# Loading the two whole output-projection units straight into their buffer by DMA, and moving one weight split from the Scalar engine to the Vector engine

A Trainium2 kernel in raw Bass, reviewed for correctness before it was run.

## The reference

~~~python
import math
import jax, jax.numpy as jnp
from jax import lax
import numpy as np
D_MODEL = 1024
BATCH = 1
SEQ = 256
DEPTH = 2
N_A = DEPTH // 2
N_B = DEPTH - N_A
D_FF = 2816
LRU_WIDTH = D_MODEL
LRU_BLOCKS = 4
LRU_BW = LRU_WIDTH // LRU_BLOCKS
CONV_W = 4
LRU_C = 8.0
N_HEADS = 16
HEAD_DIM = 64
D_ATTN = N_HEADS * HEAD_DIM
Q_BLOCK = 128
EPS = 1e-6
def rms_norm(x, gain):
    xf = x.astype(jnp.float32)
    y = xf * lax.rsqrt(jnp.mean(xf * xf, axis=-1, keepdims=True) + EPS)
    return (y * gain.astype(jnp.float32)).astype(x.dtype)
def swiglu(h, w13, w2):
    gate, up = jnp.split(h @ w13, 2, axis=-1)
    return (jax.nn.silu(gate) * up) @ w2
def causal_depthwise_conv(x, w, b):
    S = x.shape[1]
    xp = jnp.pad(x, ((0, 0), (CONV_W - 1, 0), (0, 0)))
    y = b
    for k in range(CONV_W):
        y = y + w[k] * xp[:, k:k + S]
    return y
def block_diag_linear(x, w, b):
    Bt, S, _ = x.shape
    xb = x.reshape(Bt, S, LRU_BLOCKS, LRU_BW)
    y = jnp.einsum('bsnc,ncd->bsnd', xb, w).reshape(Bt, S, LRU_WIDTH)
    return y + b
def linear_recurrence(a, u):
    def step(h, au):
        a_t, u_t = au
        h = a_t * h + u_t
        return h, h
    h0 = jnp.zeros((a.shape[0], a.shape[2]), jnp.float32)
    _, hs = lax.scan(step, h0, (jnp.swapaxes(a, 0, 1), jnp.swapaxes(u, 0, 1)))
    return jnp.swapaxes(hs, 0, 1)
def rglru_block(h, w_in, conv_w, conv_b, w_r, b_r, w_i, b_i, lam, w_out):
    gate_br, rec = jnp.split(h @ w_in, 2, axis=-1)
    gate_br = jax.nn.gelu(gate_br)
    xc = causal_depthwise_conv(rec, conv_w, conv_b)
    r = jax.nn.sigmoid(block_diag_linear(xc, w_r, b_r))
    i = jax.nn.sigmoid(block_diag_linear(xc, w_i, b_i))
    log_a = -LRU_C * r.astype(jnp.float32) * jax.nn.softplus(-lam.astype(jnp.float32))
    a = jnp.exp(log_a)
    mult = jnp.sqrt(-jnp.expm1(2.0 * log_a))
    u = mult * (i * xc).astype(jnp.float32)
    hs = linear_recurrence(a, u)
    y = hs.astype(h.dtype) * gate_br
    return y @ w_out
def heads(t):
    Bt, S, _ = t.shape
    return t.reshape(Bt, S, N_HEADS, HEAD_DIM).transpose(0, 2, 1, 3)
def shared_kv(x, kv_gain, w_kv, k_gain):
    hkv = rms_norm(x, kv_gain)
    k, v = jnp.split(hkv @ w_kv, 2, axis=-1)
    k = rms_norm(heads(k), k_gain)
    return k, heads(v)
def stick_breaking_attention(q, k, v):
    S = q.shape[2]
    scale = HEAD_DIM ** -0.5
    outs = []
    for blk in range(S // Q_BLOCK):
        q0 = blk * Q_BLOCK
        end = q0 + Q_BLOCK
        z = jnp.einsum('bhqd,bhkd->bhqk', q[:, :, q0:end], k[:, :, :end]).astype(jnp.float32) * scale
        t_pos = q0 + jnp.arange(Q_BLOCK)[:, None]
        s_pos = jnp.arange(end)[None, :]
        mask = s_pos < t_pos
        log_stay = jnp.where(mask, -jax.nn.softplus(z), 0.0)
        stay_after = lax.cumsum(log_stay, axis=3, reverse=True) - log_stay
        log_w = jax.nn.log_sigmoid(z) + stay_after
        w = jnp.where(mask, jnp.exp(log_w), 0.0)
        o = jnp.einsum('bhqk,bhkd->bhqd', w, v[:, :, :end].astype(jnp.float32))
        outs.append(o.astype(v.dtype))
    return jnp.concatenate(outs, axis=2)
def stick_breaking_block(h, k, v, w_q, q_gain, w_o):
    q = rms_norm(heads(h @ w_q), q_gain)
    o = stick_breaking_attention(q, k, v)
    Bt, _, S, _ = o.shape
    o = o.transpose(0, 2, 1, 3).reshape(Bt, S, D_ATTN)
    return o @ w_o
def first_inputs(seed: int = 0) -> dict:
    key = jax.random.key(seed)
    keys = jax.random.split(key, 32)
    counter = [0]
    f32 = jnp.float32
    def nk():
        k = keys[counter[0]]
        counter[0] += 1
        return k
    def w(shape, fan_in, scale=1.0):
        return jax.random.normal(nk(), shape, f32) * (scale * fan_in ** -0.5)
    def gain(shape):
        return 1.0 + 0.02 * jax.random.normal(nk(), shape, f32)
    def bias(shape):
        return 0.02 * jax.random.normal(nk(), shape, f32)
    a0 = jax.random.uniform(nk(), (N_A, LRU_WIDTH), f32, 0.9, 0.999)
    return {
        "x": jax.random.normal(nk(), (BATCH, SEQ, D_MODEL), f32),
        "ffn1_norm": gain((DEPTH, D_MODEL)),
        "ffn1_w13": w((DEPTH, D_MODEL, 2 * D_FF), D_MODEL),
        "ffn1_w2": w((DEPTH, D_FF, D_MODEL), D_FF, 0.5),
        "mix_norm": gain((DEPTH, D_MODEL)),
        "a_w_in": w((N_A, D_MODEL, 2 * LRU_WIDTH), D_MODEL),
        "a_conv_w": w((N_A, CONV_W, LRU_WIDTH), CONV_W),
        "a_conv_b": bias((N_A, LRU_WIDTH)),
        "a_w_r": w((N_A, LRU_BLOCKS, LRU_BW, LRU_BW), LRU_BW),
        "a_b_r": bias((N_A, LRU_WIDTH)),
        "a_w_i": w((N_A, LRU_BLOCKS, LRU_BW, LRU_BW), LRU_BW),
        "a_b_i": bias((N_A, LRU_WIDTH)),
        "a_lambda": jnp.log(a0) - jnp.log1p(-a0),
        "a_w_out": w((N_A, LRU_WIDTH, D_MODEL), LRU_WIDTH),
        "kv_norm": gain((D_MODEL,)),
        "w_kv": w((D_MODEL, 2 * D_ATTN), D_MODEL),
        "k_norm": gain((HEAD_DIM,)),
        "b_w_q": w((N_B, D_MODEL, D_ATTN), D_MODEL),
        "q_norm": gain((N_B, HEAD_DIM)),
        "b_w_o": w((N_B, D_ATTN, D_MODEL), D_ATTN),
        "ffn2_norm": gain((DEPTH, D_MODEL)),
        "ffn2_w13": w((DEPTH, D_MODEL, 2 * D_FF), D_MODEL),
        "ffn2_w2": w((DEPTH, D_FF, D_MODEL), D_FF, 0.5),
    }
def first_block(x, ffn1_norm, ffn1_w13, ffn1_w2, mix_norm, a_w_in, a_conv_w, a_conv_b,
              a_w_r, a_b_r, a_w_i, a_b_i, a_lambda, a_w_out, kv_norm, w_kv, k_norm,
              b_w_q, q_norm, b_w_o, ffn2_norm, ffn2_w13, ffn2_w2):
    k_shared = None
    v_shared = None
    for l in range(DEPTH):
        if l == N_A:
            k_shared, v_shared = shared_kv(x, kv_norm, w_kv, k_norm)
        x = x + 0.5 * swiglu(rms_norm(x, ffn1_norm[l]), ffn1_w13[l], ffn1_w2[l])
        h = rms_norm(x, mix_norm[l])
        if l < N_A:
            x = x + rglru_block(h, a_w_in[l], a_conv_w[l], a_conv_b[l], a_w_r[l], a_b_r[l],
                                a_w_i[l], a_b_i[l], a_lambda[l], a_w_out[l])
        else:
            j = l - N_A
            x = x + stick_breaking_block(h, k_shared, v_shared, b_w_q[j], q_norm[j], b_w_o[j])
        x = x + 0.5 * swiglu(rms_norm(x, ffn2_norm[l]), ffn2_w13[l], ffn2_w2[l])
    return x
GRID_W = 64
CTX_LEN = 256
FOUR_GROUPS = 4
FOUR_GC = D_MODEL // 8
FOUR_WIDTH = FOUR_GROUPS * FOUR_GC
NA_HEADS = 8
NA_HEAD_DIM = D_MODEL // 16
NA_WIDTH = NA_HEADS * NA_HEAD_DIM
NA_WIN_ROWS = 8
NA_WIN_COLS = 16
POOL_SIZES = (2, 4, 8, 16)
POOL_GC = D_MODEL // len(POOL_SIZES)
MLP_HIDDEN = 4 * D_MODEL
N_MOD = 6
RMS_EPS = 1e-6
N_EVEN = (DEPTH + 1) // 2
N_ODD = DEPTH // 2
def rms_norm_2(x, g):
    xf = x.astype(jnp.float32)
    y = xf * lax.rsqrt(jnp.mean(xf * xf, axis=-1, keepdims=True) + RMS_EPS)
    return (y * g.astype(jnp.float32)).astype(x.dtype)
def modulate(xn, shift, scale):
    return xn * (1.0 + scale) + shift
def sq_relu_mlp(u, w1, w2):
    a = jnp.maximum(u @ w1, 0.0)
    return (a * a) @ w2
def fourier_mix(f, w_four):
    B, N, _ = f.shape
    fg = f.reshape(B, N, FOUR_GROUPS, FOUR_GC).transpose(0, 2, 1, 3)
    mixed = jnp.fft.fft2(fg.astype(jnp.float32), norm="ortho").real.astype(f.dtype)
    out = jnp.einsum('bgnc,gcd->bngd', mixed, w_four)
    return out.reshape(B, N, FOUR_WIDTH)
def neighbourhood_attention(q, k, v, k_ctx, v_ctx, rpb):
    B, N, H, dh = q.shape
    rows = N // GRID_W
    wr = min(NA_WIN_ROWS, rows)
    def to_grid(a):
        return a.reshape(B, rows, GRID_W, H, dh).transpose(0, 3, 1, 2, 4)
    qg, kg, vg = to_grid(q), to_grid(k), to_grid(v)
    r = jnp.arange(rows)
    row_start = jnp.clip(r - wr // 2, 0, rows - wr)
    row_idx = row_start[:, None] + jnp.arange(wr)[None, :]
    kb = kg[:, :, row_idx]
    vb = vg[:, :, row_idx]
    cidx = jnp.arange(GRID_W)
    col_start = jnp.clip(cidx - NA_WIN_COLS // 2, 0, GRID_W - NA_WIN_COLS)
    col_mask = (cidx[None, :] >= col_start[:, None]) & (cidx[None, :] < col_start[:, None] + NA_WIN_COLS)
    dr = row_idx - r[:, None] + (NA_WIN_ROWS - 1)
    dc = jnp.clip(cidx[None, :] - cidx[:, None] + (NA_WIN_COLS - 1), 0, 2 * NA_WIN_COLS - 2)
    bias = rpb[:, dr[:, None, :, None], dc[None, :, None, :]]
    scale = dh ** -0.5
    s_win = jnp.einsum('bhrqd,bhrjkd->bhrqjk', qg, kb).astype(jnp.float32) * scale + bias.astype(jnp.float32)
    s_win = jnp.where(col_mask[:, None, :], s_win, -jnp.inf)
    s_win = s_win.reshape(B, H, rows, GRID_W, wr * GRID_W)
    s_ctx = jnp.einsum('bhrqd,blhd->bhrql', qg, k_ctx).astype(jnp.float32) * scale
    p = jax.nn.softmax(jnp.concatenate([s_win, s_ctx], axis=-1), axis=-1)
    p_win = p[..., :wr * GRID_W].reshape(B, H, rows, GRID_W, wr, GRID_W).astype(v.dtype)
    p_ctx = p[..., wr * GRID_W:].astype(v.dtype)
    o = jnp.einsum('bhrqjk,bhrjkd->bhrqd', p_win, vb) + jnp.einsum('bhrql,blhd->bhrqd', p_ctx, v_ctx)
    return o.transpose(0, 2, 3, 1, 4).reshape(B, N, H * dh)
def context_attention(qc, kc, vc):
    B, L, H, dh = qc.shape
    s = jnp.einsum('blhd,bmhd->bhlm', qc, kc).astype(jnp.float32) * (dh ** -0.5)
    p = jax.nn.softmax(s, axis=-1).astype(vc.dtype)
    return jnp.einsum('bhlm,bmhd->blhd', p, vc).reshape(B, L, H * dh)
def split_heads(a):
    return a.reshape(a.shape[0], a.shape[1], NA_HEADS, NA_HEAD_DIM)
def even_mixer(u, uc, w_in, w_four, q_g, k_g, rpb, w_out, update_ctx):
    p = u @ w_in
    f, q, k, v = jnp.split(p, [FOUR_WIDTH, FOUR_WIDTH + NA_WIDTH, FOUR_WIDTH + 2 * NA_WIDTH], axis=-1)
    q = rms_norm_2(split_heads(q), q_g)
    k = rms_norm_2(split_heads(k), k_g)
    v = split_heads(v)
    kvc = uc @ w_in[:, FOUR_WIDTH + NA_WIDTH:]
    kc, vc = jnp.split(kvc, [NA_WIDTH], axis=-1)
    kc = rms_norm_2(split_heads(kc), k_g)
    vc = split_heads(vc)
    o_four = fourier_mix(f, w_four)
    o_na = neighbourhood_attention(q, k, v, kc, vc, rpb)
    y = jnp.concatenate([o_four, o_na], axis=-1) @ w_out
    if not update_ctx:
        return y, None
    fc, qc = jnp.split(uc @ w_in[:, :FOUR_WIDTH + NA_WIDTH], [FOUR_WIDTH], axis=-1)
    qc = rms_norm_2(split_heads(qc), q_g)
    yc = jnp.concatenate([fourier_mix(fc, w_four), context_attention(qc, kc, vc)], axis=-1) @ w_out
    return y, yc
def multiscale_pool(u):
    N = u.shape[1]
    uf = u.astype(jnp.float32)
    zeros = jnp.zeros((uf.shape[0], 1, uf.shape[2]), jnp.float32)
    cs = jnp.concatenate([zeros, jnp.cumsum(uf, axis=1)], axis=1)
    t = jnp.arange(N)
    outs = []
    for gi, w in enumerate(POOL_SIZES):
        sl = slice(gi * POOL_GC, (gi + 1) * POOL_GC)
        lo = jnp.clip(t - w // 2, 0, N)
        hi = jnp.clip(t + w - w // 2, 0, N)
        csg = cs[..., sl]
        s = jnp.take(csg, hi, axis=1) - jnp.take(csg, lo, axis=1)
        cnt = (hi - lo).astype(jnp.float32)[None, :, None]
        outs.append(s / cnt - uf[..., sl])
    return jnp.concatenate(outs, axis=-1).astype(u.dtype)
def pool_mixer(u, w_pool, pool_scale):
    B, N, _ = u.shape
    pooled = multiscale_pool(u).reshape(B, N, len(POOL_SIZES), POOL_GC)
    y = jnp.einsum('bngc,gcd->bngd', pooled, w_pool).reshape(B, N, D_MODEL)
    return y * pool_scale
def second_inputs(seed: int = 0) -> dict:
    key = jax.random.key(seed)
    ks = jax.random.split(key, 20)
    f32 = jnp.float32
    n = lambda k, s: jax.random.normal(k, s, f32)
    return {
        "x": n(ks[0], (BATCH, SEQ, D_MODEL)),
        "c": n(ks[1], (BATCH, D_MODEL)),
        "ctx": n(ks[2], (BATCH, CTX_LEN, D_MODEL)),
        "c_ctx": n(ks[3], (D_MODEL,)),
        "w_mod": n(ks[4], (DEPTH, D_MODEL, N_MOD * D_MODEL)) * D_MODEL ** -0.5,
        "b_mod": n(ks[5], (DEPTH, N_MOD * D_MODEL)) * 0.02,
        "norm1_g": 1.0 + 0.02 * n(ks[6], (DEPTH, D_MODEL)),
        "norm2_g": 1.0 + 0.02 * n(ks[7], (DEPTH, D_MODEL)),
        "w_in_even": n(ks[8], (N_EVEN, D_MODEL, FOUR_WIDTH + 3 * NA_WIDTH)) * D_MODEL ** -0.5,
        "w_four": n(ks[9], (N_EVEN, FOUR_GROUPS, FOUR_GC, FOUR_GC)) * FOUR_GC ** -0.5,
        "q_norm_g": 1.0 + 0.02 * n(ks[10], (N_EVEN, NA_HEAD_DIM)),
        "k_norm_g": 1.0 + 0.02 * n(ks[11], (N_EVEN, NA_HEAD_DIM)),
        "rpb": 0.1 * n(ks[12], (N_EVEN, NA_HEADS, 2 * NA_WIN_ROWS - 1, 2 * NA_WIN_COLS - 1)),
        "w_out_even": n(ks[13], (N_EVEN, FOUR_WIDTH + NA_WIDTH, D_MODEL)) * (FOUR_WIDTH + NA_WIDTH) ** -0.5,
        "w_pool": n(ks[14], (N_ODD, len(POOL_SIZES), POOL_GC, POOL_GC)) * POOL_GC ** -0.5,
        "pool_scale": 1.0 + 0.1 * n(ks[15], (N_ODD, D_MODEL)),
        "w_mlp1": n(ks[16], (DEPTH, D_MODEL, MLP_HIDDEN)) * D_MODEL ** -0.5,
        "w_mlp2": n(ks[17], (DEPTH, MLP_HIDDEN, D_MODEL)) * MLP_HIDDEN ** -0.5,
    }
def second_block(x, c, ctx, c_ctx, w_mod, b_mod, norm1_g, norm2_g, w_in_even, w_four, q_norm_g, k_norm_g,
              rpb, w_out_even, w_pool, pool_scale, w_mlp1, w_mlp2):
    h, hc = x, ctx
    sc = jax.nn.silu(c)
    scc = jax.nn.silu(c_ctx)
    for l in range(DEPTH):
        update_ctx = any(j % 2 == 0 for j in range(l + 1, DEPTH))
        need_ctx_in = (l % 2 == 0) or update_ctx
        mod = (sc @ w_mod[l] + b_mod[l])[:, None, :]
        sh1, sc1, g1, sh2, sc2, g2 = jnp.split(mod, N_MOD, axis=-1)
        u = modulate(rms_norm_2(h, norm1_g[l]), sh1, sc1)
        if need_ctx_in:
            mod_c = scc @ w_mod[l] + b_mod[l]
            csh1, csc1, cg1, csh2, csc2, cg2 = jnp.split(mod_c, N_MOD, axis=-1)
            uc = modulate(rms_norm_2(hc, norm1_g[l]), csh1, csc1)
        if l % 2 == 0:
            e = l // 2
            y, yc = even_mixer(u, uc, w_in_even[e], w_four[e], q_norm_g[e], k_norm_g[e], rpb[e],
                               w_out_even[e], update_ctx)
        else:
            o = l // 2
            y = pool_mixer(u, w_pool[o], pool_scale[o])
            yc = pool_mixer(uc, w_pool[o], pool_scale[o]) if update_ctx else None
        h = h + g1 * y
        h = h + g2 * sq_relu_mlp(modulate(rms_norm_2(h, norm2_g[l]), sh2, sc2), w_mlp1[l], w_mlp2[l])
        if update_ctx:
            hc = hc + cg1 * yc
            hc = hc + cg2 * sq_relu_mlp(modulate(rms_norm_2(hc, norm2_g[l]), csh2, csc2), w_mlp1[l], w_mlp2[l])
    return h
def setup_inputs(seed=0):
    out = dict(first_inputs(seed))
    for name, value in second_inputs(seed + 1).items():
        if name != "x":
            out[name + "_2"] = value
    return out
def reference(
    x, ffn1_norm, ffn1_w13, ffn1_w2, mix_norm, a_w_in, a_conv_w, a_conv_b, a_w_r, a_b_r, a_w_i,
    a_b_i, a_lambda, a_w_out, kv_norm, w_kv, k_norm, b_w_q, q_norm, b_w_o, ffn2_norm, ffn2_w13,
    ffn2_w2, c_2, ctx_2, c_ctx_2, w_mod_2, b_mod_2, norm1_g_2, norm2_g_2, w_in_even_2, w_four_2,
    q_norm_g_2, k_norm_g_2, rpb_2, w_out_even_2, w_pool_2, pool_scale_2, w_mlp1_2, w_mlp2_2,
):
    x = first_block(
        x, ffn1_norm, ffn1_w13, ffn1_w2, mix_norm, a_w_in, a_conv_w, a_conv_b, a_w_r, a_b_r,
        a_w_i, a_b_i, a_lambda, a_w_out, kv_norm, w_kv, k_norm, b_w_q, q_norm, b_w_o, ffn2_norm,
        ffn2_w13, ffn2_w2,
    )
    return second_block(
        x, c_2, ctx_2, c_ctx_2, w_mod_2, b_mod_2, norm1_g_2, norm2_g_2, w_in_even_2, w_four_2,
        q_norm_g_2, k_norm_g_2, rpb_2, w_out_even_2, w_pool_2, pool_scale_2, w_mlp1_2, w_mlp2_2,
    )
_drawn_inputs = setup_inputs
def setup_inputs(seed=0):
    import zlib
    import numpy as np
    out = dict(_drawn_inputs(seed))
    spreads = {}
    factors = {'ffn1_norm': 8.0,
     'mix_norm': 4.568,
     'a_b_r': 8.0,
     'a_b_i': 8.0,
     'kv_norm': 5.112,
     'k_norm': 8.0,
     'q_norm': 8.0,
     'ffn2_norm': 8.0,
     'norm1_g_2': 7.466,
     'norm2_g_2': 14.7,
     'q_norm_g_2': 24.853,
     'k_norm_g_2': 8.0,
     'rpb_2': 64.0,
     'pool_scale_2': 28.168}
    for name, (base, spread) in spreads.items():
        noise = np.random.default_rng([zlib.crc32(name.encode()), seed]).standard_normal(out[name].shape)
        drawn = base * np.exp(spread * noise) if base else spread * noise
        out[name] = __import__('jax').numpy.asarray(drawn.astype(out[name].dtype))
    for name, factor in factors.items():
        out[name] = (out[name] * factor).astype(out[name].dtype)
    return out
~~~

## The kernel before

This version passed the check below.

Parts that the change does not touch are left out, as marked.

~~~python
from contextlib import ExitStack
import numpy as np
from concourse import bass, mybir
F32 = mybir.dt.float32
F32R = mybir.dt.float32r
ALU = mybir.AluOpType
ACT = mybir.ActivationFunctionType
AX_X = mybir.AxisListType.X
P = 128
D = 1024
T = 256
NC = D // P
FF = 2816
FFS = FF // P
MLP = 4096
MLS = MLP // P // 2
CONV = 4
HD = 64
EPS = 1e-6
NMOD = 6
BIG = -1e30
UNIT = 1024
RING = 8
AHEAD = 6
LAG = 2
OPS_AT = 4160
GROUPS = [(0, 0), (0, 1), (0, 4), (0, 5), (0, 2), (0, 3), (0, 6), (0, 7), (0, 8), (0, 9), (0, 10), (0, 11)]
GROUPS += [(1, _n) for _n in range(12)]
HOME = {"ffn0": range(0, 4), "ffn1": range(4, 8), "ffn2": range(8, 13), "ffn3": range(13, 18), "mlp0": range(18, 22),
        "mlp1": range(22, 24)}
CTX_GROUPS = [[0, 1], [4, 5]]
MODS_AT = {"ffn0": [0] * 6 + [1] * 16, "ffn1": [0] * 6 + [1] * 16, "ffn2": [0] * 4 + [1, 1, 2, 1, 2, 1] + [1] * 12,
           "ffn3": [0] * 4 + [1, 1, 2, 1, 2, 1] + [1] * 12, "mlp0": [0] * 6 + [2] * 8 + [0] * 2, "mlp1": [0] * 6 + [1] * 8 + [0] * 2}
ORDER = {}
for _name, _mods in MODS_AT.items():
    assert sum(_mods) == 4 * len(HOME[_name])
    _lag, _wide = (LAG, 1) if _name[:3] == "ffn" else (1, 2)
    ORDER[_name] = []
# ... lines 39 to 46 left out
PHASES = [("ffn0", 0), ("rec", 8), ("gates", 12), ("wout", 8), ("ffn1", 0),
          ("k", 8), ("v", 8), ("ffn2", 0), ("q", 8), ("wo", 8), ("ffn3", 0),
          ("k2", 4), ("f2", 4), ("q2", 4), ("v2", 4), ("four", 2), ("woe", 8), ("mlp0", 0), ("pool", 2), ("mlp1", 0)]
AT = {}
_n = 0
for _name, _count in PHASES:
    AT[_name] = _n
    _n += len(ORDER[_name]) if _name in ORDER else _count
UNITS = _n
assert UNITS % RING == 0
def unit_at(name, kind, j):
    return AT[name] + ORDER[name].index((kind, j))
def end_of(name):
    return AT[name] + len(ORDER[name])
MOD_UNIT = {}
for _name, _groups in HOME.items():
    _m = [n for n, (kind, _) in enumerate(ORDER[_name]) if kind == "mod"]
    for _i, _p in enumerate(_m):
        MOD_UNIT[AT[_name] + _p] = (_groups[_i // 4], _i % 4)
MOD_ACC, MOD_FREE = {}, {}
for _name, _groups in HOME.items():
    for _i, _g in enumerate(_groups):
        MOD_ACC[_g] = _g % 2
        MOD_FREE[_g] = max([g + 1 for g in range(_g) if MOD_ACC[g] == MOD_ACC[_g]], default=0)
MOD_BACK = {}
for _c, (_g, _q) in MOD_UNIT.items():
    if _q:
        MOD_BACK[_c] = _c - max(c for c in MOD_UNIT if c < _c)
WHOLE = (AT["wout"], AT["wout"] + 1)
SPLIT = []
for _c in range(UNITS):
    SPLIT.append((SPLIT[-1] if SPLIT else 0) + (_c not in MOD_UNIT and _c not in WHOLE))
SMALL = ["ffn1_0", "ffn1_1", "mix_0", "mix_1", "kv", "ffn2_0", "ffn2_1", "n1_0", "n1_1", "n2_0", "n2_1",
         "cw0", "cw1", "cw2", "cw3", "cb", "br", "bi", "lam", "pscale"]
COL = {n: NC * i for i, n in enumerate(SMALL)}
COL["cond"] = NC * len(SMALL)
COL["bmod"] = COL["cond"] + 2 * NC
COL["kg"] = COL["bmod"] + 2 * NMOD * NC
COL["qg"], COL["qg2"], COL["kg2"] = COL["kg"] + 1, COL["kg"] + 2, COL["kg"] + 3
NSMALL = COL["kg"] + 4
CC = {"ident": 0, "ones": 128, "tri": 256, "stick": 384, "colmask": 768}
NCONST = CC["colmask"] + HD
NLATE = 1024 + 2 * P
STICK = T + P
TABW = 4 * 6 * HD
TY = {n: NC * i for i, n in enumerate(["cond", "cond2", "negabs", "e", "den", "q", "q2", "poly", "sp4", "nsp4", "relu",
                                       "G1", "Gc", "G2", "H1", "H2", "Gp", "s", "na", "na_rest", "tok", "tok_scale", "s_third", "s_one", "brh", "bih", "kcol", "kh", "kh1", "kh2", "kh3",
                                       "ky", "ky1", "ky2", "ky3"])}
OPS = {n: i for i, n in enumerate("ffn0 mix0 y ffn1 kv ffn2 mix1 att ffn3 even mixed mlp0 pool mlp1".split())}
ACC = {n: i for i, n in enumerate("ffn0 rec gate wout ffn1 k v ffn2 q wo ffn3 k2 fq2 v2 woe mlp0 pool mlp1".split())}
RD = {n: i for i, n in enumerate("ffn0 rec gate wout ffn1 k v ffn2 wo ffn3 k2 fq2 v2 woe mlp0 pool mlp1".split())}
NORMS = "start ffn0 wout ffn1 ctx ffn2 wo ffn3 woe pool".split()
NRM = {n: i for i, n in enumerate(NORMS)}
NORM_BANK = {n: 0 for n in ("start", "wout", "ctx", "wo", "ffn3", "woe", "pool")}
PE_SUMS = ["ffn3"]
POOL_SUMS = {"ctx": 0}
DVE_SUMS = {n: i for i, n in enumerate(n for n in NORMS if n not in PE_SUMS and n not in POOL_SUMS)}
ROOTS = {n: i for i, n in enumerate(n for n in NORMS if n != "ffn2")}
TS = T + 2
KCOL = 300
POOL_REACH = [1, 2, 4, 8]
CTX_FROM = 10
ATT_PUMP = [AT["wo"] + 4, AT["wo"] + 6] + [AT["ffn3"] + _g for _g in range(6)]
ATT_LO = [AT["wo"] + _n for _n in (2, 2, 3, 5, 7, 9, 11, 13)]
PLAIN = 4
WIDE = 9
TOKENS = MLS - 2
UP_BANK = [4, 5, 7, 6] + [4 + 2 * (_j % 2) for _j in range(PLAIN, FFS)]
NA_PUMP = [AT["woe"] + _n for _n in (4, 5, 6, 7, 8, 9, 9, 10)]
GATE_UNITS = [AT["gates"] + _n for _n in (0, 1, 2, 4, 8, 9, 10, 11)]
R_UNITS = [AT["gates"] + _n for _n in (3, 6)]
I_UNITS = [AT["gates"] + _n for _n in (5, 7)]
FFN_AT = {f"ffn{_n}": _n for _n in range(4)}
TURN_ORDER = (0, 2, 1, 3)
TURN_AT = {"ffn0": 0, "ffn1": 1, "ffn2": 2, "ffn3": 3, "mlp0": 4, "mlp1": 5}
FF_TOKENS = FFS - 3
STEPS = {"ffn0": 0, "ffn1": FFS, "ffn2": 2 * FFS, "ffn3": 3 * FFS, "mlp0": 4 * FFS, "mlp1": 4 * FFS + MLS}
class Signals:
    def __init__(self, sem):
# ... lines 126 to 133 left out
        self.out_done = sem("out_done")
        self.hi_ready = sem("hi_ready")
        self.first_unit_in = sem("first_unit_in")
        self.lo_ready = sem("lo_ready")
        self.unit_used = sem("unit_used")
        self.operand_hi = sem("operand_hi")
        self.operand_ready = sem("operand_ready")
# ... lines 141 to 153 left out
        self.both_hi = sem("both_hi")
        self.both_lo = sem("both_lo")
        self.tok_sums = sem("tok_sums")
        self.zeros_set = sem("zeros_set")
        self.sums_copied = sem("sums_copied")
        self.up_added = sem("up_added")
        self.gated = sem("gated")
        self.relu_done = sem("relu_done")
        self.shift_hi = sem("shift_hi")
        self.shift_lo = sem("shift_lo")
        self.hid_f32 = sem("hid_f32")
        self.first_down = sem("first_down")
        self.hid_hi_ready = sem("hid_hi_ready")
        self.hid_ready = sem("hid_ready")
        self.cond_silu = sem("cond_silu")
        self.mod_mac = sem("mod_mac")
        self.mod_summed = sem("mod_summed")
        self.mod_in = sem("mod_in")
        self.mod_biased = sem("mod_biased")
        self.ctx_summed = sem("ctx_summed")
        self.ctx_mod_in = sem("ctx_mod_in")
        self.dve_chain = sem("dve_chain")
        self.lam_abs = sem("lam_abs")
        self.lam_exp = sem("lam_exp")
        self.lam_ready = sem("lam_ready")
        self.conv_first = sem("conv_first")
        self.conv_tap = sem("conv_tap")
        self.xc_hi = sem("xc_hi")
        self.xc_lo = sem("xc_lo")
        self.gelu_done = sem("gelu_done")
        self.r_ready = sem("r_ready")
        self.i_ready = sem("i_ready")
        self.r_read = sem("r_read")
        self.i_read = sem("i_read")
        self.mixed_in = sem("mixed_in")
        self.lru_tanh = sem("lru_tanh")
        self.lru_decay = sem("lru_decay")
        self.lru_m2 = sem("lru_m2")
        self.lru_sqrt = sem("lru_sqrt")
        self.lru_y = sem("lru_y")
        self.kv_scale = sem("kv_scale")
        self.k_cols = sem("k_cols")
        self.k_cols_read = sem("k_cols_read")
        self.k_sq = sem("k_sq")
        self.k_sum = sem("k_sum")
        self.k_ms = sem("k_ms")
        self.k_root = sem("k_root")
        self.k_turned = sem("k_turned")
        self.k_out = sem("k_out")
        self.q_cols = sem("q_cols")
        self.q_sq = sem("q_sq")
        self.q_sum = sem("q_sum")
        self.q_ms = sem("q_ms")
        self.q_log = sem("q_log")
        self.q_root = sem("q_root")
# ... lines 209 to 265 left out
def build(nc, stream, x_in, ctx_in, small, consts, late, poolmat, tab, out):
    with ExitStack() as es:
        def sb(name, cols, dt=F32):
            return es.enter_context(nc.sbuf_tensor(name, [P, cols], dt))
        raw = sb("raw", RING * UNIT)
        w_hi = sb("w_hi", RING * UNIT, F32R)
        w_lo = sb("w_lo", RING * UNIT, F32R)
        x_t = sb("x", NC * T)
        hid_hi_t = sb("hid_hi", 2 * 512, F32R)
# ... lines 275 to 282 left out
        buf = [sb(f"buf{n}", 2048) for n in range(5)]
        buf5 = sb("buf5", NC * (T + CONV - 1))
        mod_row = sb("mod_row", 512)
        pool_sh = sb("pool_sh", 4 * NC, F32R)
        psum = es.enter_context(nc.psum_tensor("psum", [P, 8, 512], F32))
# ... lines 288 to 306 left out
        mod = mod_t[:, :].rearrange("p (l c j) -> p l j c", l=2, c=2)
        pad = buf5[:, :].rearrange("p (k t) -> p k t", k=NC)
        whole = [buf5[:, 0:UNIT], buf5[:, UNIT:2 * UNIT]]
        zeros = hid_hi[:, 0, :]
        t2, sil, h32 = buf5[:, 0:512], buf5[:, 512:768], buf5[:, 768:1280]
        third, t_one = buf[4][:, 0:512], buf5[:, 1280:1792]
        low_sums = buf5[:, 1024:1536].rearrange("p (k t) -> p k t", k=2)
        mod_acc = [buf[0][:, 0:512], buf[0][:, 512:1024]]
        ctx_acc = [buf[0][:, 1024:1536], buf[0][:, 1536:2048]]
        ms, root_t = nrm[:, 0:512], nrm[:, 512:1024]
        head_rs = buf5[:, 1536:2048]
        mlp_sums = buf5[:, 1280:1792].rearrange("p (k t) -> p k t", k=2)
        n_att = 2 * STICK
        z_slots = [buf[3 + n // 2][:, (n % 2) * n_att:(n % 2 + 1) * n_att] for n in range(4)]
        sp_slots = [buf5[:, 0:n_att], buf5[:, n_att:2 * n_att], nrm[:, 0:n_att]]
        q_tok = [[buf[0][:, 1024:1536], buf[0][:, 1536:2048]], [buf5[:, 1536:2048], buf[3][:, 1536:2048]]]
        eps_ms = buf[4][:, 1536:1792]
        na_slots = [buf5[:, 0:512], buf5[:, 512:1024], nrm[:, 0:512], nrm[:, 512:1024]]
        ident, ones, tri = (cst[:, CC[n]:CC[n] + P] for n in ("ident", "ones", "tri"))
        stick = cst[:, CC["stick"]:CC["stick"] + STICK]
# ... lines 327 to 347 left out
        def sem(name):
            return es.enter_context(nc.semaphore(name))
        S = Signals(sem)
        raw_landed = [sem(f"raw_landed{n}") for n in range(RING // 2)]
        tab_in = [sem(f"tab_in{n}") for n in range(2)]
        block = es.enter_context(nc.Block())
        @block.sync
        def _(sp):
            sp.dma_start(raw[:, 0:UNIT], stream[0][:, 0:UNIT]).then_inc(S.first_unit_in, 16)
            sp.dma_start(prm[:, :], small).then_inc(S.params_in, 16)
            sp.dma_start(x_t[:, 0:1024], x_in[:, 0:1024]).then_inc(S.x_front_in, 16)
            sp.dma_start(x_t[:, 1024:2048], x_in[:, 1024:2048]).then_inc(S.x_rest_in, 16)
            sp.dma_start(raw[:, UNIT:2 * UNIT], stream[0][:, UNIT:2 * UNIT]).then_inc(raw_landed[0], 16)
            def load(pair, src, i=0):
                slot = pair % (RING // 2)
                sp.dma_start(raw[:, 2 * slot * UNIT:2 * (slot + 1) * UNIT], src).then_inc(raw_landed[slot], 16)
            for pair in range(1, RING // 2):
                load(pair, stream[pair])
                if pair == 1:
                    sp.dma_start(cst[:, 0:CC["tri"]], consts[:, 0:CC["tri"]]).then_inc(S.consts_in, 16)
            with sp.Fori(1, UNITS // RING) as i:
                for slot in range(RING // 2):
                    sp.wait_ge(S.lo_ready, RING * i + 2 * slot + 2 - RING)
                    load(slot, stream[i * (RING // 2) + slot])
            sp.wait_ge(S.out_done, 4 * 16)
        @block.gpsimd
        def _(pool):
# ... lines 375 to 380 left out
                        pool.wait_ge(S.pool_sum, 3 * m + b - 1)
                    a = buf[4][:, half(0)]
                    gp.tensor_tensor(a, a, buf[4][:, half(b)], ALU.add).then_inc(S.pool_sum, 1)
                pool.wait_ge(S.pool_sum, 3 * m + 3)
                gp.tensor_tensor(buf[4][:, 0:T], buf[4][:, 0:T], buf[4][:, T:2 * T], ALU.add).then_inc(S.ctx_ssq, 1)
            def group_sum(acc, done, count, dst, landed, landings):
                gp.partition_all_reduce(mod_row[:, :], acc, P, bass.bass_isa.ReduceOp.add).then_inc(done, 1)
                pool.wait_ge(done, count)
                pool.dma_start(dst, mod_row[0:1, :].rearrange("o (p m) -> o p m", m=4)).then_inc(landed, 16)
                pool.wait_ge(landed, 16 * landings)
            def last_unit(g):
                return max(c for c, (group, _) in MOD_UNIT.items() if group == g)
            def sum_groups(name):
                for g in HOME[name]:
                    l, at = GROUPS[g][0], 4 * GROUPS[g][1]
                    pool.wait_ge(S.lo_ready, last_unit(g) + 1)
                    group_sum(mod_acc[MOD_ACC[g]], S.mod_summed, g + 1, mod[:, l, at:at + 4, 0], S.mod_in, g + 1)
                    for f in range(2):
                        if g == CTX_GROUPS[f][-1]:
                            for n in range(2):
                                at = 4 * GROUPS[CTX_GROUPS[f][n]][1]
                                group_sum(ctx_acc[n], S.ctx_summed, 2 * f + n + 1, mod[:, 0, at:at + 4, 1], S.ctx_mod_in, 2 * f + n + 1)
            pool.wait_ge(S.hi_ready, 4)
            pool.dma_start(cst[:, CC["tri"]:], consts[:, CC["tri"]:]).then_inc(S.mixer_consts_in, 16)
            for n, name in enumerate(NORMS):
                if name == "ffn0":
                    sum_groups("ffn0")
                if name == "ctx":
                    pool.wait_ge(S.acc_ready, 4 * ACC["wout"] + 4)
                    pool.dma_start(buf[3][:, :], ctx_in).then_inc(S.ctx_in, 16)
                    sum_groups("ffn1")
                if name == "woe":
                    sum_groups("ffn2")
                    sum_groups("ffn3")
                    pool.wait_ge(S.acc_ready, 4 * ACC["ffn3"] + 4)
                    pool.dma_start(buf5[:, 0:NLATE], late).then_inc(S.late_in, 16)
                    pool.dma_start(buf[2][:, 0:TABW], tab[0]).then_inc(tab_in[0], 16)
                    pool.wait_ge(S.mixed_lo, 4)
                    pool.dma_start(buf[4][:, 0:TABW], tab[1]).then_inc(tab_in[1], 16)
                if name == "pool":
                    pool.wait_ge(S.na_max, 16)
                    pool.dma_start(buf[2][:, :], poolmat).then_inc(S.poolmat_in, 16)
                    sum_groups("mlp0")
                if name in POOL_SUMS:
                    sum_squares(n)
            sum_groups("mlp1")
        @block.scalar
        def _(act):
            sc = nc.scalar
            nxt = [0]
            def split_hi(c):
                if c in MOD_UNIT or c in WHOLE:
                    return
                slot = c % RING
                if c == 0:
                    act.wait_ge(S.first_unit_in, 16)
                else:
                    act.wait_ge(raw_landed[slot // 2], 16 * (c // RING + 1))
                before = [n for n in range(c - RING, -1, -RING) if n not in MOD_UNIT and n not in WHOLE]
                if before:
                    act.wait_ge(S.unit_used, SPLIT[before[0]] + 1)
                u = slice(slot * UNIT, (slot + 1) * UNIT)
                sc.activation(w_hi[:, u], raw[:, u], ACT.Copy).then_inc(S.hi_ready, 1)
            def pump_to(last):
                while nxt[0] <= min(last, UNITS - 1):
                    split_hi(nxt[0])
                    nxt[0] += 1
            def pump_one(last):
                if nxt[0] <= min(last, UNITS - 1):
                    split_hi(nxt[0])
                    nxt[0] += 1
            def x_updated(name, b):
                if name == "start":
                    act.wait_ge(S.x_front_in if b < 2 else S.x_rest_in, 16)
                    act.wait_ge(S.params_in, 16)
                else:
                    act.wait_ge(S.acc_read, 4 * RD[name] + b + 1)
            def square(n, src, b):
                if b == 0 and n:
# ... lines 460 to 528 left out
            def sqrelu(name):
                c0, h0, m = AT[name], STEPS[name], int(name == "mlp1")
                assert nxt[0] == c0 + AHEAD + 2
                last = min(end_of(name) + 4, UNITS)
                def pumped(j):
# ... lines 534 to 595 left out
            gain_operand("mix_0", "ffn0", early=AT["rec"] + AHEAD)
            pump_to(AT["gates"] + 6)
            xc = ck(buf[0])
            act.wait_ge(S.mod_summed, HOME["ffn0"][-1] + 1)
# ... lines 600 to 606 left out
            def xc_hi(b):
                act.wait_ge(S.conv_tap, 2 * (CONV - 1) * (b + 1))
                sc.activation(u_hi[:, 2 * b:2 * b + 2, T:2 * T], xc[:, 2 * b:2 * b + 2, :], ACT.Copy)\
                  .then_inc(S.xc_hi, 1)
# ... lines 611 to 640 left out
            xc_hi(0)
            pump_to(AT["gates"] + 7)
            xc_hi(1)
            pump_to(AT["gates"] + 8)
            sc.preload_act_table_set("exp_and_others")
            r_gate(0)
            r_tanh(0)
            xc_hi(2)
            pump_to(AT["gates"] + 9)
            r_gate(1)
            decay(0)
            xc_hi(3)
            i_gate(0)
            r_gate(2)
            pump_to(AT["gates"] + 10)
            i_gate(1)
            r_gate(3)
# ... lines 658 to 660 left out
            r_tanh(2)
            pump_to(AT["gates"] + 11)
            i_gate(3)
            decay(2)
# ... lines 665 to 831 left out
            four_hi(3)
            pt = [buf[0][:, 0:1024], buf5[:, 1024:2048]]
            def na_exp(i):
                act.wait_ge(S.na_max, i + 1)
# ... lines 836 to 888 left out
            mlp_hi("pool", "H2", 0)
            for b in range(4):
                if b < 3:
                    mlp_hi("pool", "H2", b + 1)
                square(NRM["pool"], x_t, b)
            pump_to(AT["mlp1"] + AHEAD + 1)
            root("pool")
            sqrelu("mlp1")
            for b in range(4):
                act.wait_ge(S.acc_read, 4 * RD["mlp1"] + b + 1)
                act.dma_start(out[:, half(b)], x_t[:, half(b)]).then_inc(S.out_done, 16)
        @block.vector
        def _(dve):
            ve = nc.vector
            nxt = [0]
            chain = [0]
            def link(ins):
                chain[0] += 1
                ins.then_inc(S.dve_chain, 1)
                dve.wait_ge(S.dve_chain, chain[0])
            def split_lo(c):
                if c in MOD_UNIT:
                    modulate(c, *MOD_UNIT[c])
                    return
                u = slice((c % RING) * UNIT, (c % RING + 1) * UNIT)
                if c in WHOLE:
                    dve.wait_ge(raw_landed[c % RING // 2], 16 * (c // RING + 1))
                    ve.tensor_copy(whole[c - WHOLE[0]], raw[:, u]).then_inc(S.lo_ready, 1)
                    return
                dve.wait_ge(S.hi_ready, SPLIT[c])
                ve.tensor_tensor(w_lo[:, u], raw[:, u], w_hi[:, u].bitcast(F32), ALU.subtract).then_inc(S.lo_ready, 1)
            macs = [0]
            def accumulate(acc, w, k, which):
                c = ty("cond", 2 * k + which)
                if k == 0:
                    return ve.tensor_scalar(acc, w, c, None, ALU.mult)
                return ve.scalar_tensor_tensor(acc, w, c, acc, ALU.mult, ALU.add)
            def mac_done(ins):
                macs[0] += 1
                ins.then_inc(S.mod_mac, 1)
            def modulate(c, g, q):
                dve.wait_ge(raw_landed[(c % RING) // 2], 16 * (c // RING + 1))
                if g == 0 and q == 0:
                    dve.wait_ge(S.cond_silu, 1)
                if q == 0 and MOD_FREE[g]:
                    dve.wait_ge(S.mod_summed, MOD_FREE[g])
                f = 0 if g in CTX_GROUPS[0] else 1
                ctx = g in CTX_GROUPS[f]
                if ctx and q == 0 and f == 1:
                    dve.wait_ge(S.ctx_summed, 2)
                n = CTX_GROUPS[f].index(g) if ctx else None
                acc = mod_acc[MOD_ACC[g]]
                w = [raw[:, (c % RING) * UNIT + kk * 512:(c % RING) * UNIT + (kk + 1) * 512] for kk in range(2)]
                if q:
                    dve.wait_ge(S.lo_ready, c - MOD_BACK[c] + 1)
                mac_done(accumulate(acc, w[0], 2 * q, 0))
                first = macs[0]
# ... lines 946 to 949 left out
                if ctx:
                    mac_done(ins)
                    dve.wait_ge(S.mod_mac, first + 1)
                    ins = accumulate(ctx_acc[n], w[1], 2 * q + 1, 1)
                ins.then_inc(S.lo_ready, 1)
            def pump_to(last):
                while nxt[0] <= min(last, UNITS - 1):
# ... lines 957 to 979 left out
            def update_x(name, coef=None, banks=range(4)):
                for b in banks:
                    acc_ready(name, b)
                    if coef is None or isinstance(coef, float):
                        ins = ve.scalar_tensor_tensor(x_t[:, half(b)], psum[:, b, :], coef or 1.0, x_t[:, half(b)],
                                                      ALU.mult, ALU.add)
                    else:
# ... lines 987 to 1116 left out
            def sqrelu(name):
                c0, h0, m = AT[name], STEPS[name], int(name == "mlp1")
                gain = "H2" if m else "G2"
                assert nxt[0] == c0 + (AHEAD + 2 if name == "mlp0" else AHEAD)
                last = min(end_of(name) + 4, UNITS)
                def pumped(j):
# ... lines 1123 to 1223 left out
            for b in range(4):
                base = 2 * (CONV - 1) * b
                for tap in range(1, CONV):
                    for kk in range(2):
                        if tap == 1:
                            dve.wait_ge(S.conv_first, 2 * b + kk + 1)
                        else:
                            dve.wait_ge(S.conv_tap, base + 2 * (tap - 2) + kk + 1)
                        k = 2 * b + kk
                        ve.scalar_tensor_tensor(xc[:, k, :], pad[:, k, tap:tap + T], col(f"cw{tap}", k), xc[:, k, :],
                                                ALU.mult, ALU.add).then_inc(S.conv_tap, 1)
                if b:
                    pump_to(AT["gates"] + 6 + b)
# ... lines 1237 to 1609 left out
        def _(pe):
            te = nc.tensor
            def unit_ready(c, i=0):
                pe.wait_ge(S.lo_ready, RING * i + c + 1)
            def operand(name, k):
                pe.wait_ge(S.operand_ready, NC * OPS[name] + k + 1)
# ... lines 1616 to 1636 left out
            def product(dst, c, at, hi, lo, first, last, begins=None):
# ... lines 1638 to 1640 left out
                if done:
                    ins.then_inc(S.unit_used, done)
                    begun[0] = c
                te.matmul(dst, w_hi[:, w], lo, start=False, stop=False, skip_group_check=True)
# ... lines 1645 to 1652 left out
            def second_unit(c, dst):
                at = (c % RING) * UNIT
                pe.wait_ge(S.hi_ready, SPLIT[c])
                for k in range(NC):
                    w = slice(at + k * P, at + (k + 1) * P)
                    ins = te.matmul(dst, w_hi[:, w], u_hi[:, k, 0:T], start=k == 0, stop=False, skip_group_check=True)
                    if k == 0:
                        ins.then_inc(S.unit_used, 1)
                        begun[0] = c
                    te.matmul(dst, w_hi[:, w], u_lo(k), start=False, stop=False, skip_group_check=True)
                unit_ready(c)
                for k in range(NC):
# ... lines 1665 to 1667 left out
            def by_chunk(c, op, dsts, done, w=T, shared=True, between=None):
                unit_ready(c + len(dsts) - 1)
                for k in range(NC):
                    operand(op, k)
                    hi, lo = (u_hi[:, k, 0:T], u_lo(k)) if w == T else (m_hi[:, k, 0:w], m_lo[:, k, 0:w])
                    for s in range(len(dsts)):
                        ins = product(dsts[s], c + s, k * P, hi, lo,
                                      k == 0 and (s % 2 == 0 or not shared), k == NC - 1,
                                      begins=int(k == (NC - 1 if s else 2 if between else 0)))
                        if k == NC - 1 and s % 2:
# ... lines 1678 to 1707 left out
            def up(c, i, j, bank, h0):
                if not isinstance(j, int) or j > 2:
                    pe.wait_ge(S.up_scaled, h0 + j - 1)
                all_k(c, i, bank2(bank)[:, 0, :])
                all_k(c + 1, i, bank2(bank)[:, 1, :]).then_inc(S.up_ready, 1)
            def wide_hi(c, i, bank, both=u_both):
                at = (c % RING) * UNIT
                pe.wait_ge(S.hi_ready, (RING - 2) * i + SPLIT[c])
                for k in range(NC):
                    ins = te.matmul(bank2(bank), w_hi[:, at + k * P:at + (k + 1) * P], both[:, k, :], start=k == 0, stop=False,
                                    skip_group_check=True)
                    if k == 0:
                        first = ins
                return first
            def wide_lo(c, i, bank, at_half=1, hi=u_hi):
                at = (c % RING) * UNIT
                unit_ready(c, i)
                for k in range(NC):
# ... lines 1726 to 1730 left out
            def wide_up(c, i, j, bank, h0, a0):
                if not isinstance(j, int) or j > PLAIN + 1:
                    pe.wait_ge(S.up_added, a0 + j - PLAIN - 1)
                else:
                    pe.wait_ge(S.up_scaled, h0 + j - 1)
                wide_hi(c, i, bank).then_inc(S.unit_used, 1)
                wide_hi(c + 1, i, bank + 1)
                wide_lo(c, i, bank)
                first, last = wide_lo(c + 1, i, bank + 1)
                first.then_inc(S.unit_used, 1)
                last.then_inc(S.up_ready, 1)
                begun[0] = c + 1
            def token_products(b, c, hi, lo, first, last, begins):
                w = slice((c % RING) * UNIT + (b % 2) * 512, (c % RING) * UNIT + (b % 2 + 1) * 512)
                t = slice((b // 2) * P, (b // 2 + 1) * P)
                ins = te.matmul(psum[:, b, :], hi[:, t], w_hi[:, w], start=first, stop=False, skip_group_check=True)
                if begins:
                    ins.then_inc(S.unit_used, 1)
                te.matmul(psum[:, b, :], lo[:, t], w_hi[:, w], start=False, stop=False, skip_group_check=True)
                return te.matmul(psum[:, b, :], hi[:, t], w_lo[:, w], start=False, stop=last, skip_group_check=True)
            def turn_tokens(name):
# ... lines 1752 to 1800 left out
            def sqrelu(name, norm, between=None):
                c0, h0, m = AT[name], STEPS[name], int(name == "mlp1")
                def up_pair(j):
# ... lines 1804 to 1806 left out
                    if j >= WIDE:
                        if j == WIDE:
                            pe.wait_ge(S.both_lo, NC * (m + 1))
                        wide_hi(c, 0, bank, m_both).then_inc(S.unit_used, 1)
                        wide_hi(c + 1, 0, bank + 1, m_both)
                        wide_lo(c, 0, bank, 0, m_both)
                        began, done = wide_lo(c + 1, 0, bank + 1, 0, m_both)
                        began.then_inc(S.unit_used, 1)
                        done.then_inc(S.up_ready, 1)
                        begun[0] = c + 1
# ... lines 1817 to 1882 left out
                diagonal_block(R_UNITS[n // 2], n, 0, T, S.r_ready, done)
            def i_block(n, done):
                pe.wait_ge(S.r_read, 2 * n + 2)
                diagonal_block(I_UNITS[n // 2], n, 0, T, S.i_ready, done)
            for k in range(3):
                operand("mix0", k)
                gate_chunk(k, 1)
            r_block(0, 1)
            gate_chunk(3, 0)
            r_block(1, 0)
            i_block(0, 2)
            r_block(2, 0)
            i_block(1, 0)
            r_block(3, 1)
            i_block(2, 1)
            gate_chunk(4, 0)
            i_block(3, 0)
            gate_chunk(5, 2)
            unit_ready(GATE_UNITS[7])
            for n in range(NC):
                for k in (6, 7):
                    ins = product(bank2(4 + n // 2)[:, n % 2, :], GATE_UNITS[k], n * P, u_hi[:, k, 0:T], u_lo(k),
                                  False, k == NC - 1, begins=int(n == (0 if k == 6 else NC - 1)))
                if n % 2:
                    ins.then_inc(S.acc_ready, 1)
            begun[0] = GATE_UNITS[NC - 1]
            pe.wait_ge(S.i_read, NC)
            pe.wait_ge(S.lru_y, 1)
            for k, c in enumerate(WHOLE):
                unit_ready(c)
                for n in range(NC):
                    ins = te.matmul(bank2(n // 2)[:, n % 2, :], whole[k][:, n * P:(n + 1) * P], ck(buf[1])[:, k, :],
                                    start=k == 0 and n % 2 == 0, stop=False, skip_group_check=True)
            project("wout", "y", 0, first=2, unit0=AT["wout"] + 2)
            swiglu("ffn1", "wout")
            def token_product(dst, c, at, k, tt, first, last, t0=0):
                w, t = slice((c % RING) * UNIT + at, (c % RING) * UNIT + at + 512), slice(t0 + tt * P, t0 + (tt + 1) * P)
                ins = te.matmul(dst, u_hi[:, k, t], w_hi[:, w], start=first, stop=False)
                if begun[0] != c:
                    ins.then_inc(S.unit_used, 1)
                    begun[0] = c
                te.matmul(dst, u_hi[:, k, t], w_lo[:, w], start=False, stop=False)
                return te.matmul(dst, u_lo(k, t.start, t.stop), w_hi[:, w], start=False, stop=last)
            def project_tokens(name, b0, free, hooks):
                for k in range(NC):
                    operand("kv", k)
                    unit_ready(AT[name] + k)
                    for b in range(4):
                        if k == 0:
                            free(b)
                        ins = token_product(psum[:, b0 + b, :], AT[name] + k, (b % 2) * 512, k, b // 2, k == 0, k == NC - 1, T)
                        if k == NC - 1:
                            ins.then_inc(S.acc_ready, 1)
                    if k in hooks:
                        hooks[k]()
# ... lines 1938 to 2055 left out
            for tt in range(2):
                for k in range(NC):
                    at = ((AT["k2"] + k // 2) % RING) * UNIT + (k % 2) * 512
                    w, t, dst = slice(at, at + 512), slice(T + tt * P, T + (tt + 1) * P), psum[:, 4 + tt, :]
                    te.matmul(dst, u_hi[:, k, t], w_hi[:, w], start=k == 0, stop=False)
                    te.matmul(dst, u_hi[:, k, t], w_lo[:, w], start=False, stop=False)
                    ins = te.matmul(dst, u_lo(k, t.start, t.stop), w_hi[:, w], start=False, stop=k == NC - 1)
                    if tt == 0 and k == 3:
                        norm_sum("ffn3")
# ... lines 2065 to 2078 left out
            def turn_queries2():
                pe.wait_ge(S.q2_scaled, 2)
                pe.wait_ge(S.dft1_out, 4)
                for b in range(2):
# ... lines 2083 to 2086 left out
                    ins.then_inc(S.q2_turned, 1)
            dftc = buf5[:, 1024:1024 + 2 * P]
            def token_dft(g):
                if g == 0:
# ... lines 2091 to 2095 left out
                for qt in range(2):
                    at = qt * 512
                    ins = te.matmul(psum[:, 4 + g % 2, :], buf[4][:, at + g * P:at + (g + 1) * P],
                                    buf5[:, at:at + 512], start=qt == 0, stop=qt == 1)
                ins.then_inc(S.dft1, 1)
            def channel_dft(g):
# ... lines 2102 to 2236 left out
            def pool_channels(g, halves=(0, 1)):
                if g % 2 == 0:
                    unit_ready(AT["pool"] + g // 2)
                for kk in halves:
                    k = 2 * g + kk
                    operand("pool", k)
                    for qt in range(2):
                        t = slice(qt * P, (qt + 1) * P)
                        ins, _ = pool_block(bank2(4 + g)[:, qt, :], g, kk, m_hi[:, k, t], m_lo[:, k, t], kk == 0 and qt == 0)
                        if g == 0 and kk == 0 and qt == 0:
                            ins.then_inc(S.unit_used, 1)
            def pool_shift(g):
                for kk in range(2):
# ... lines 2250 to 2252 left out
                    if g == 2 and kk == 0:
                        ins.then_inc(S.unit_used, 1)
                if g % 2:
                    end.then_inc(S.shift_rows, 1)
# ... lines 2257 to 2353 left out
def shape_constants():
# ... lines 2355 to 2365 left out
    cst[:, CC["colmask"]:CC["colmask"] + HD] = np.tile(np.where(window, 0.0, BIG), (2, 1))
# ... lines 2367 to 2391 left out
def kernel(**inputs):
# ... lines 2393 to 2402 left out
    for name, a in arrays.items():
        arrays[name] = np.ascontiguousarray(a)
        args[name] = nc.dram_tensor(name, a.shape, mybir.dt.from_np(a.dtype), kind="ExternalInput").ap()
    out = nc.dram_tensor("out", (P, NC * T), F32, kind="ExternalOutput").ap()
# ... lines 2407 to 2410 left out
~~~

## The change

The first two `wout` units are used as plain fp32, and the Vector engine used to copy them from the ring into `buf5`. The GpSimd queue now loads that pair directly from `stream` into `buf5` once the convolution has released it, and the Vector engine only advances `lo_ready` for those two units. The Vector time this frees goes to making the high part of the last gate unit (`DVE_HI`), which relieves the Scalar engine during the gate and recurrence phase.

~~~diff
--- before.py
+++ after.py
@@ -72,8 +72,10 @@
 for _c, (_g, _q) in MOD_UNIT.items():
     if _q:
         MOD_BACK[_c] = _c - max(c for c in MOD_UNIT if c < _c)
 WHOLE = (AT["wout"], AT["wout"] + 1)
+DVE_HI = AT["gates"] + 11
+assert WHOLE[0] % 2 == 0 and DVE_HI - RING not in MOD_UNIT
 SPLIT = []
 for _c in range(UNITS):
     SPLIT.append((SPLIT[-1] if SPLIT else 0) + (_c not in MOD_UNIT and _c not in WHOLE))
 SMALL = ["ffn1_0", "ffn1_1", "mix_0", "mix_1", "kv", "ffn2_0", "ffn2_1", "n1_0", "n1_1", "n2_0", "n2_1",
@@ -177,8 +179,10 @@
         self.lam_exp = sem("lam_exp")
         self.lam_ready = sem("lam_ready")
         self.conv_first = sem("conv_first")
         self.conv_tap = sem("conv_tap")
+        self.whole_in = sem("whole_in")
+        self.hi_by_dve = sem("hi_by_dve")
         self.xc_hi = sem("xc_hi")
         self.xc_lo = sem("xc_lo")
         self.gelu_done = sem("gelu_done")
         self.r_ready = sem("r_ready")
@@ -404,8 +408,10 @@
             pool.dma_start(cst[:, CC["tri"]:], consts[:, CC["tri"]:]).then_inc(S.mixer_consts_in, 16)
             for n, name in enumerate(NORMS):
                 if name == "ffn0":
                     sum_groups("ffn0")
+                    pool.wait_ge(S.conv_tap, 2 * (CONV - 1) * 4)
+                    pool.dma_start(buf5[:, 0:2 * UNIT], stream[WHOLE[0] // 2]).then_inc(S.whole_in, 16)
                 if name == "ctx":
                     pool.wait_ge(S.acc_ready, 4 * ACC["wout"] + 4)
                     pool.dma_start(buf[3][:, :], ctx_in).then_inc(S.ctx_in, 16)
                     sum_groups("ffn1")
@@ -428,9 +434,9 @@
         def _(act):
             sc = nc.scalar
             nxt = [0]
             def split_hi(c):
-                if c in MOD_UNIT or c in WHOLE:
+                if c in MOD_UNIT or c in WHOLE or c == DVE_HI:
                     return
                 slot = c % RING
                 if c == 0:
                     act.wait_ge(S.first_unit_in, 16)
@@ -912,10 +918,16 @@
                     return
                 u = slice((c % RING) * UNIT, (c % RING + 1) * UNIT)
                 if c in WHOLE:
                     dve.wait_ge(raw_landed[c % RING // 2], 16 * (c // RING + 1))
-                    ve.tensor_copy(whole[c - WHOLE[0]], raw[:, u]).then_inc(S.lo_ready, 1)
+                    dve.sem_inc(S.lo_ready, 1)
                     return
+                if c == DVE_HI:
+                    dve.wait_ge(raw_landed[c % RING // 2], 16 * (c // RING + 1))
+                    dve.wait_ge(S.unit_used, SPLIT[c - RING] + 1)
+                    ve.tensor_copy(w_hi[:, u], raw[:, u]).then_inc(S.hi_by_dve, 1)
+                    dve.wait_ge(S.hi_by_dve, 1)
+                    dve.sem_inc(S.hi_ready, 1)
                 dve.wait_ge(S.hi_ready, SPLIT[c])
                 ve.tensor_tensor(w_lo[:, u], raw[:, u], w_hi[:, u].bitcast(F32), ALU.subtract).then_inc(S.lo_ready, 1)
             macs = [0]
             def accumulate(acc, w, k, which):
@@ -1906,8 +1918,9 @@
                 if n % 2:
                     ins.then_inc(S.acc_ready, 1)
             begun[0] = GATE_UNITS[NC - 1]
             pe.wait_ge(S.i_read, NC)
+            pe.wait_ge(S.whole_in, 16)
             pe.wait_ge(S.lru_y, 1)
             for k, c in enumerate(WHOLE):
                 unit_ready(c)
                 for n in range(NC):
~~~

## The check

The check is the build for the chip, then a run in the instruction-level simulator with its race detector on. The run must end, and the outputs must be finite and agree with the reference within bounds. The ways it can end:

A. it passes
B. a data race: two accesses to the same memory (SBUF, PSUM or DRAM) that nothing orders, a PSUM bank conflict among them
C. a semaphore race: a wait that different increments can meet, or an increment or clear that is not ordered with a wait and can change what the wait sees
D. deadlock or hang: instructions wait on each other for ever, whether the build finds the cycle, the simulator stops, or the run times out
E. NaN or inf turns up in an output or on the way
F. wrong values: finite, but they differ from the reference by more than the check allows
G. a read of memory that was never written or still holds another tile's data, or an access out of bounds
H. the build refuses the kernel: no space, an operand or instruction that the hardware rules do not allow, or a check of the builder such as low-precision accumulation
I. the chip stops the program with an error

## The review, before the run

**Indices.** From `PHASES`, `ffn0` has 82 units, so `rec` starts at 82, `gates` at 90 and `wout` at 102. `WHOLE` is (102, 103) and the pair index is 51, so `stream[WHOLE[0] // 2]` is the right source. `DVE_HI` is 101 (slot 5), and `DVE_HI - RING` is 93, a gate unit. Both assertions hold. `SPLIT[93]`, `SPLIT[100]`, `SPLIT[101]` and `SPLIT[104]` are 78, 85, 86 and 87.

**buf5.** `pad` overlays the destination. The Pool queue waits `conv_tap` >= 24, which is 4 banks x 3 taps x 2. Each first tap waited `conv_first`, so the tap-0 accesses are covered as well. The tensor engine waits `whole_in` >= 16 before reading `whole`. The visible scratch views of `buf5` appear to belong to other phases. A hidden use between the convolution and `wout` would race, but the old copy needed nearly the same window.

**Pool progress.** The new wait follows `sum_groups("ffn0")`, and the next Pool work is at `ctx`. The convolution needs nothing later from Pool, so there is no cycle.

**w_hi slot 5.** The Vector engine waits `unit_used` >= 79. `i_block(0, 2)` meets this after `r_block(1, 0)`, the last use of unit 93. The old code had the same dependency through the Scalar engine, so no new deadlock appears. `hi_by_dve` orders the copy before the subtraction that reads it. Rounding into F32R on a Vector write is already used for `w_lo`.

**raw.** Units 102 and 103 still land in the ring. The Vector engine still waits `raw_landed[3]` >= 208 before releasing them.

**lo_ready (least trusted).** Every increment used to ride on a Vector instruction and fire at its completion, in unit order. Units 102 and 103 now use `dve.sem_inc(S.lo_ready, 1)`, which carries no data instruction. The Trainium skill's PSUM page says a sequencer-only increment waits only for earlier engine instructions to be dispatched, not completed.

The preceding unit, 101, ends with `ve.tensor_tensor(w_lo...).then_inc(S.lo_ready, 1)`. Nothing in `split_lo` waits for that subtraction. The only wait before the `sem_inc` is on `raw_landed[3]`. That load was released at `lo_ready` >= 96, so it says nothing about unit 101.

With units 0 to 100 done the count is 101. If 101 and 102 are pumped together, the two bare increments can lift it to 103 while the subtraction is still running. Two waits are exposed:
- `unit_ready(GATE_UNITS[7])` waits for 102 and then reads `w_lo` of unit 101.
- SP's wait for 102 at i = 13, slot 2 allows raw slots 4 and 5 to be overwritten while the subtraction reads slot 5.

Either wait can be met by the subtraction or by a `sem_inc`. It is safe if hidden Vector code between the two pumps waits on a later Vector completion, such as through `link`.

**hi_ready.** This semaphore now has two incrementing engines. The Vector engine waited for 85 before it adds 86, so the lower side is ordered. On the upper side, ACT skips 101, 102 and 103, and its next split is 104. That split waits on `raw_landed[0]` (loaded at `lo_ready` >= 98) and `unit_used` >= `SPLIT[96]` + 1. Neither follows the Vector engine's unit 101. Unless ACT waits on later Vector work before that pump, its increment may arrive as number 86. 86 is then a value that either increment can produce. The Vector engine's own data stays safe through `hi_by_dve`, but the semaphore order is ambiguous.

**Numerics.** The operands of the `wout` product are the same fp32 weights. No shape or layout changes.

Two counters have lost their single ordered source, and no visible line restores the order. A pass depends on where the hidden pumps fall.

A 0.32, B 0.13, C 0.43, D 0.04, E 0.01, F 0.03, G 0.01, H 0.03, I 0.00

Forecast: C

## The result

The version failed with a semaphore race.

~~~text
SemaphoreRace: SP (I-15914) waits for semaphore $111 lo_ready >= 102, which can be met by DVE (I-3702) (incremented it to 101), DVE (I-3723) (incremented it to 102) and also by DVE (I-3702) (incremented it to 101), DVE (I-3725) (incremented it to 103): on hardware the wait may pass after either.
~~~

## The repair

A later version passed the same check. Against the failing version:

~~~diff
--- before.py
+++ after.py
@@ -913,27 +913,27 @@
                 ins.then_inc(S.dve_chain, 1)
                 dve.wait_ge(S.dve_chain, chain[0])
             def split_lo(c):
                 if c in MOD_UNIT:
                     modulate(c, *MOD_UNIT[c])
                     return
                 u = slice((c % RING) * UNIT, (c % RING + 1) * UNIT)
                 if c in WHOLE:
                     dve.wait_ge(raw_landed[c % RING // 2], 16 * (c // RING + 1))
+                    dve.wait_ge(S.lo_ready, c)
                     dve.sem_inc(S.lo_ready, 1)
                     return
                 if c == DVE_HI:
                     dve.wait_ge(raw_landed[c % RING // 2], 16 * (c // RING + 1))
                     dve.wait_ge(S.unit_used, SPLIT[c - RING] + 1)
                     ve.tensor_copy(w_hi[:, u], raw[:, u]).then_inc(S.hi_by_dve, 1)
                     dve.wait_ge(S.hi_by_dve, 1)
-                    dve.sem_inc(S.hi_ready, 1)
-                dve.wait_ge(S.hi_ready, SPLIT[c])
+                dve.wait_ge(S.hi_ready, SPLIT[c] - (c >= DVE_HI))
                 ve.tensor_tensor(w_lo[:, u], raw[:, u], w_hi[:, u].bitcast(F32), ALU.subtract).then_inc(S.lo_ready, 1)
             macs = [0]
             def accumulate(acc, w, k, which):
                 c = ty("cond", 2 * k + which)
                 if k == 0:
                     return ve.tensor_scalar(acc, w, c, None, ALU.mult)
                 return ve.scalar_tensor_tensor(acc, w, c, acc, ALU.mult, ALU.add)
             def mac_done(ins):
                 macs[0] += 1
@@ -1718,19 +1718,19 @@
                                       begins=None if begins is None else begins * (kk == 0 and mo == 0))
                 ins.then_inc(done, 1)
             def up(c, i, j, bank, h0):
                 if not isinstance(j, int) or j > 2:
                     pe.wait_ge(S.up_scaled, h0 + j - 1)
                 all_k(c, i, bank2(bank)[:, 0, :])
                 all_k(c + 1, i, bank2(bank)[:, 1, :]).then_inc(S.up_ready, 1)
             def wide_hi(c, i, bank, both=u_both):
                 at = (c % RING) * UNIT
-                pe.wait_ge(S.hi_ready, (RING - 2) * i + SPLIT[c])
+                pe.wait_ge(S.hi_ready, (RING - 2) * i + SPLIT[c] - (c >= DVE_HI))
                 for k in range(NC):
                     ins = te.matmul(bank2(bank), w_hi[:, at + k * P:at + (k + 1) * P], both[:, k, :], start=k == 0, stop=False,
                                     skip_group_check=True)
                     if k == 0:
                         first = ins
                 return first
             def wide_lo(c, i, bank, at_half=1, hi=u_hi):
                 at = (c % RING) * UNIT
                 unit_ready(c, i)
~~~

## Which parts matter

Each of these was run through the same check:

- only the part of the repair at lines 922 to 922 (from `dve.sem_inc(S.lo_ready, 1)`) of the failing version: passed the check
- only the part of the repair at lines 929 to 930 (from `dve.sem_inc(S.hi_ready, 1)`) of the failing version: failed with a semaphore race, as before
- only the part of the repair at lines 1727 to 1727 (from `pe.wait_ge(S.hi_ready, (RING - 2) * i + SPLIT[c])`) of the failing version: failed with a semaphore race, as before

## Why

**The lines.** The change replaced `ve.tensor_copy(whole[c - WHOLE[0]], raw[:, u]).then_inc(S.lo_ready, 1)` with `dve.sem_inc(S.lo_ready, 1)`. Before it, every `lo_ready` step visible in `split_lo` and `modulate` was attached to a Vector data instruction. The steps therefore came in unit order, each at its instruction's completion. A bare increment has no data instruction to wait for. Its one guard is the wait on `raw_landed`, which says only that the ring load has arrived.

**The arithmetic.** `ffn0` has 82 units, so `rec` starts at 82, `gates` at 90 and `wout` at 102. Unit 101 is `DVE_HI`, and units 102 and 103 are `WHOLE`. Each unit adds one to `lo_ready`, so unit c brings it to c + 1. The message then reads:
- I-3702 brings the count to 101 and belongs to unit 100.
- I-3723 brings it to 102 and is unit 101's `ve.tensor_tensor(w_lo[:, u], ...)`.
- I-3725 brings it to 103 and is the bare increment for unit 102.

This match is inferred from the counts. The numbers 3723 and 3725 leave room for one instruction between them, which fits the `raw_landed` wait.

SP waits for `RING * i + 2 * slot + 2 - RING`, which is 102 at i = 13, slot 2. From 101 the count can reach 102 through the subtraction or through the bare increment, if that one fires while the subtraction is still running. Those are the two ways the tool lists. The wait is meant to free raw slots 4 and 5, and unit 101 sits in slot 5. If the bare increment meets it, SP may reload the slot that the subtraction still reads. The tensor engine's `unit_ready(GATE_UNITS[7])` also waits for 102 and then reads unit 101's `w_lo`. The message names only SP.

**The repair.** The part at line 922 adds `dve.wait_ge(S.lo_ready, c)` before the bare increment, and alone it passed. For c = 102 the Vector queue waits until unit 101's subtraction has raised the count to 102. For c = 103 it waits for 103. This is a cure: the real increments are now ordered, and a count of 102 again means that unit 101 is finished. It adds no cycle, since the awaited increments come earlier in the same queue.

**The rest.** Lines 929 to 930 and line 1727 concern `hi_ready`. Each alone failed as before. They fit together: with the `hi_ready` increment gone, later thresholds must drop by one, for unit 104 from 87 to 86. With line 922 alone, the Vector engine's `hi_ready` increment remained and the check passed. That increment was therefore not the fault reported.

**Not settled.** Nothing shown says why `hi_ready` with two incrementing engines is accepted; the ordering may lie in lines left out. Nor is it shown how early the bare increment would fire in practice.

## On a chip

Yes, it could do harm: the Trainium skill's PSUM page says a sequencer-only semaphore increment waits for earlier engine instructions to be dispatched, not completed, so `lo_ready` could reach 102 while unit 101's subtraction runs. By the code, SP could then overwrite raw slot 5 under that read, or the tensor engine could multiply with an unfinished `w_lo`, giving wrong values without an error. How often the timing would allow it is not shown.

## The review in hindsight

The review chose C and named the fault. The deciding step was: "Nothing in `split_lo` waits for that subtraction. The only wait before the `sem_inc` is on `raw_landed[3]`." It worked out the count of 101 after unit 100 and found the very SP wait in the message, 102 at i = 13, slot 2.

One suspicion was borne out for `lo_ready` alone: "Two counters have lost their single ordered source, and no visible line restores the order." For `hi_ready` the run with only line 922 repaired passed, with the Vector engine's `hi_ready` increment still in place. The review did condition that suspicion on ACT's hidden waits, and it ranked `lo_ready` as least trusted, so the forecast did not rest on the weaker half alone.

## What to carry to other kernels

When a data instruction that carries a semaphore increment is removed and a bare increment put in its place, check what orders that increment after the engine's earlier work. By the Trainium skill's PSUM page, a sequencer-only increment with no drain or wait on that work ahead of it is no completion signal for what was dispatched before it. If one counter mixes attached and bare increments, list the waits whose threshold lies between them and ask which subsets of increments reach it. Here the version that differed from the failing one by a wait of the engine on its own counter, just before the bare increment, passed the check.
